# A change to a kernel

A Trainium2 kernel in raw Bass. Each change is traced through the code before it is run; then its result is given, and at the end why.

## The inputs

From the reference program:

~~~python
D_MODEL = 1024
BATCH = 1
SEQ = 256
DEPTH = 2
POOL_WINDOWS = (2, 4, 8, 16)
N_POOL_GROUPS = len(POOL_WINDOWS)
POOL_WIDTH = D_MODEL // 2
POOL_GROUP = POOL_WIDTH // N_POOL_GROUPS
RET_HEADS = 4
RET_QK_DIM = 64
RET_V_DIM = 128
RET_WIDTH = RET_HEADS * RET_V_DIM
RET_CHUNK = 128
ROPE_BASE = 10000.0
AB_SPLITS = (POOL_WIDTH,
             POOL_WIDTH + RET_HEADS * RET_QK_DIM,
             POOL_WIDTH + 2 * RET_HEADS * RET_QK_DIM,
             POOL_WIDTH + 2 * RET_HEADS * RET_QK_DIM + RET_WIDTH)
AB_IN = POOL_WIDTH + 2 * RET_HEADS * RET_QK_DIM + 2 * RET_WIDTH
AB_OUT_IN = POOL_WIDTH + RET_WIDTH
HGRN_HEADS = 8
HGRN_EXPAND = 128
HGRN_FDIM = HGRN_HEADS * HGRN_EXPAND
HGRN_V_DIM = D_MODEL // HGRN_HEADS
HGRN_CHUNK = 32
C_SPLITS = (HGRN_FDIM, 2 * HGRN_FDIM, 2 * HGRN_FDIM + D_MODEL)
C_IN = 2 * HGRN_FDIM + 2 * D_MODEL
PEER_HEADS = 8
PEER_NKEYS = 128
PEER_EXPERTS = PEER_NKEYS * PEER_NKEYS
PEER_KEY_DIM = 256
PEER_HALF = PEER_KEY_DIM // 2
def setup_inputs(seed=0):
    out = dict(first_inputs(seed))
    for name, value in second_inputs(seed + 1).items():
        if name != "x":
            out[name + "_2"] = value
    return out
def setup_inputs(seed=0):
    import zlib
    import numpy as np
    out = dict(_drawn_inputs(seed))
    spreads = {}
    factors = {'pool_scale': 3.306, 'ret_norm_g': 3.698, 'hgrn_norm_g': 4.118}
    for name, (base, spread) in spreads.items():
        noise = np.random.default_rng([zlib.crc32(name.encode()), seed]).standard_normal(out[name].shape)
        drawn = base * np.exp(spread * noise) if base else spread * noise
        out[name] = jnp.asarray(drawn.astype(out[name].dtype))
    for name, factor in factors.items():
        out[name] = (out[name] * factor).astype(out[name].dtype)
    return out
~~~

## The kernel

This version passes the check below. Parts that the changes do not touch are left out, as marked.

~~~python
from contextlib import ExitStack
import numpy as np
import concourse.bass as bass
from concourse import mybir
F32 = mybir.dt.float32
F32R = mybir.dt.float32r
BF16 = mybir.dt.bfloat16
U32 = mybir.dt.uint32
ALU = mybir.AluOpType
ACT = mybir.ActivationFunctionType
AX = mybir.AxisListType.X
P = 128
D = 1024
DC = D // P
T = 256
# ... lines 16 to 18 left out
SLOTS = 3
NEG = -3.0e38
HEADS = 8
HP = 2 * HEADS
KEYS = 128
TOPK = 16
EARLY = 80
EXP_AT = 72
SELS = HEADS * TOPK
UNROLL = 2 * SLOTS
PARTS = 3
GB = 4
BATCHES = T // GB
PER_TURN = 4
TURNS = BATCHES // PER_TURN
VREST = KEYS - SLOTS * TURNS
assert EARLY + SLOTS * TURNS == KEYS and VREST % SLOTS == 2
# ... lines 36 to 45 left out
STREAM = [("ab_in", 16, "col"), ("ab_out", 8, "row"),
          ("wq0", HP, "col"), ("u0", KEYS, "col"), ("v0", KEYS, "row"),
          ("c_in", 32, "col"), ("c_out", 8, "row"),
          ("wq1", HP, "col"), ("u1", KEYS, "col"), ("v1", KEYS, "row"),
          ("s_in", 44, "col"), ("s_out", 16, "row"),
          ("wq2", HP, "col"), ("u2", KEYS, "col"), ("v2", KEYS, "row")]
# ... lines 52 to 54 left out
class Slab:
    def __init__(self, base, turn=None):
        self.base, self.turn = base, turn
    def __add__(self, n):
        return Slab(self.base + n, self.turn)
    def __sub__(self, n):
        return Slab(self.base - n, self.turn)
    @property
    def slot(self):
        return self.base % SLOTS
    def index(self, less=0):
        n = self.base - less
        return n if self.turn is None else self.turn * SLOTS + n
    def round(self, times=1, more=0):
        n = (self.base // SLOTS) * times + more
        return n if self.turn is None else self.turn * times + n
class Steps:
    def __init__(self, eng, sem):
        self.eng, self.sem, self.n = eng, sem, 0
    def do(self, ins):
        ins.then_inc(self.sem, 1)
        self.n += 1
    def join(self):
        self.eng.wait_ge(self.sem, self.n)
class Kernel:
    def __init__(self, nc, ctx, dram, out, stages):
        self.nc, self.d, self.out = nc, dram, out
        self.stages = stages
        self.first, self.kind, self.cols_before = {}, [], [0]
        self.count = {}
        for name, n, kind in STREAM:
# ... lines 86 to 89 left out
            for _ in range(n):
                self.kind.append(kind)
                self.cols_before.append(self.cols_before[-1] + (kind == "col"))
        self.total = len(self.kind)
        def sb(name, shape, dt=F32):
            return ctx.enter_context(nc.sbuf_tensor(name, shape, dt))
        def ps(name, shape):
            return ctx.enter_context(nc.psum_tensor(name, shape, F32))
        self.sem_names = []
        def sem(name):
            self.sem_names.append(name)
            return ctx.enter_context(nc.semaphore(name))
        self.ring = [sb(f"ring{i}", [P, D]) for i in range(SLOTS)]
        self.w_hi = [sb(f"w_hi{i}", [P, D], F32R) for i in range(SLOTS)]
        self.w_lo = [sb(f"w_lo{i}", [P, D], F32R) for i in range(SLOTS)]
        self.x_hi = sb("x_hi", [P, DC, TM], F32R)
        self.x_lo = sb("x_lo", [P, DC, TM], F32R)
        self.h = sb("h_tok", [P, NT, D])
        self.big = sb("work", [P, KEYS * T])
        self.c_hi = [sb(f"c_hi{i}", [P, T], F32R) for i in range(SLOTS)]
        self.c_lo = [sb(f"c_lo{i}", [P, T], F32R) for i in range(SLOTS)]
        self.oh1_room = sb("onehot_i1", [P, 2, GB, P])
        self.oh2_room = sb("gated_onehot_i2", [P, 2, GB, P])
        room = self.oh1_room[:, :, :, :].rearrange("p j t i -> p (j t i)")
        self.oh1 = room[:, 0:GB * P].bitcast(BF16).rearrange("p (j t i) -> p j t i", j=2, t=GB)
        self.gate = room[:, GB * P:GB * P + PARTS * T // 2].bitcast(BF16).rearrange("p (n t) -> p n t", n=PARTS)
# ... lines 116 to 124 stand in the diff
        self.small = sb("small", [P, 128])
        self.col = [ps(f"col{i}", [P, 512]) for i in range(SLOTS)]
        self.misc = ps("misc", [P, 512])
        self.acc = [ps(f"acc{i}", [P, 512]) for i in range(4)]
        self.load = [sem(f"slab_loaded{i}") for i in range(SLOTS)]
        self.hi = [sem(f"hi_ready{i}") for i in range(SLOTS)]
        self.lo = [sem(f"lo_ready{i}") for i in range(SLOTS)]
        self.used = sem("slab_used")
        self.evac = sem("column_evacuated")
# ... lines 134 to 136 left out
        self.dve_step = sem("dve_step")
# ... lines 138 to 144 left out
        self.norms = self.norms_before(None)
        self.var = sem("variance_ready")
        self.sq = sem("squares_ready")
        self.std = sem("std_ready")
        self.stored = sem("output_stored")
        self.keys = sem("keys_loaded")
        self.s_full = sem("scores_full")
        self.s_evac = sem("scores_evacuated")
        self.m_ready = sem("gate_max_subtracted")
# ... lines 154 to 160 stand in the diff
        self.coef_h = sem("coef_hi_ready")
        self.mload = [sem(f"mixer_const{i}_loaded") for i in range(3)]
        self.m = {name: sem(name) for name in (
            "pool_ready", "pool_mixed", "rope_ready", "ret_scores", "ret_probs", "ret_out", "ret_y", "ret_yT",
            "y_ready",
            "c_lb", "c_lbe", "c_f", "c_logf", "c_b", "c_exps", "c_diff", "c_expdiff", "c_kout", "c_koutT", "c_ktok", "c_qk", "c_scores", "c_probs",
            "c_state_psum", "c_state", "c_out", "c_msq", "c_y", "c_yT",
            "s_conv", "s_silu", "s_xsT", "s_xtok", "s_dt", "s_dtb", "s_exps", "s_w", "s_ln", "s_a", "s_cs", "s_diff", "s_exp2", "s_xdt", "s_btokT", "s_btok", "s_cb", "s_cbm",
            "s_st", "s_state", "s_yoff", "s_yoffd", "s_am", "s_seg", "s_E", "s_P", "s_ydiag", "s_ysum", "s_gated", "s_msq", "s_y", "s_yT")}
    def cols(self, s):
        n = self.cols_before[s.base]
        return n if s.turn is None else s.turn * SLOTS + n
    def after_s(self, name):
        return "s" in self.stages and self.stages.index("s") < self.stages.index(name)
    def rows_in_slot(self, s, more=0):
        n = sum(self.kind[m] == "row" for m in range(s.slot, s.base, SLOTS)) + more
        return n if s.turn is None else s.turn + n
    def rows(self, s, more=0):
        n = s.base - self.cols_before[s.base] + more
        return n if s.turn is None else s.turn * SLOTS + n
    def norms_before(self, stage):
        n = 0
        for name in self.stages:
            if name == stage:
                return n
            n += 2 if name == "s" else 1
        return n
# ... lines 188 to 193 stand in the diff
    def next(self, sem, n=1):
        self.skip(sem, n)
        self.eng.wait_ge(sem, self.seen[sem.name])
    def skip(self, sem, n):
        self.seen[sem.name] = self.seen.get(sem.name, 0) + n
    def count(self, sem):
        return self.seen.get(sem.name, 0)
G_AT = (0, 2 * D, 4 * D)
# ... lines 202 to 204 left out
QT = EARLY * T
SCORES = QT + HP * T
KEYT = SCORES + NT * HP * KEYS
# ... lines 208 to 210 left out
assert KEYT + HP * KEYS <= KEYS * T
def view(t, at, *shape, p=P):
    n = int(np.prod(shape))
    v = t[0:p, at:at + n]
    if len(shape) == 1:
        return v
    names = "abcd"[:len(shape)]
    sizes = dict(zip(names[1:], shape[1:], strict=True))
    return v.rearrange(f"p ({' '.join(names)}) -> p {' '.join(names)}", **sizes)
class Lay:
    def __init__(self, k, at, end=KEYS * T):
        self.k, self.at, self.end = k, at, end
    def __call__(self, *shape, p=P):
        v = view(self.k.big, self.at, *shape, p=p)
        self.at += int(np.prod(shape))
        assert self.at <= self.end, (self.at, self.end)
        return v
def slab_view(k, s):
    return (k.w_hi[s.slot][:, :].rearrange("p (c n) -> p c n", c=DC),
            k.w_lo[s.slot][:, :].rearrange("p (c n) -> p c n", c=DC))
def sync_program(k, sp):
# ... lines 232 to 236 left out
    def put(name, s, n):
        if s.turn is not None or s.base >= SLOTS:
            sp.wait_ge(k.lo[s.slot], s.round())
        src = k.d[name][:, n, :] if name[0] == "v" else k.d[name][n, :, :]
        sp.dma_start(k.ring[s.slot][:, :], src).then_inc(k.load[s.slot], 16)
    def stream(name):
        first, count = k.first[name], k.count[name]
# ... lines 244 to 247 left out
        with sp.Fori(0, rounds) as i:
# ... lines 249 to 252 left out
    def row(name, dst, i, sem):
        src = k.d[name][i:i + 1, :]
        sp.dma_start(dst, src.to_broadcast([P, src.shape[1]])).then_inc(sem, 16)
    def norm_param(slot, gain, bias=None):
        row(gain[0], view(k.big, G_AT[slot], D), gain[1], k.param[slot])
        if bias:
            row(bias[0], view(k.big, G_AT[slot] + D, D), bias[1], k.param[slot])
    def load(dst, name, i):
        sp.dma_start(dst, k.d[name]).then_inc(k.mload[i], 16)
    def keys(layer):
        if k.norms_before(f"peer{layer}"):
            sp.wait_ge(k.h_ready, k.norms_before(f"peer{layer}"))
        sp.dma_start(view(k.big, KEYT, HP, KEYS), k.d["keys"][layer]).then_inc(k.keys, 16)
    def peer(layer):
        stream(f"wq{layer}")
        keys(layer)
        stream(f"u{layer}")
        stream(f"v{layer}")
        last = Slab(k.first[f"v{layer}"] + KEYS - 1)
        sp.wait_ge(k.coef[last.slot], k.rows_in_slot(last, 1))
# ... lines 273 to 315 left out
def split_rest(k, eng, s):
    eng.wait_ge(k.hi[s.slot], s.round(1, 1))
    eng.tensor_tensor(k.w_lo[s.slot][:, :], k.ring[s.slot][:, :], k.w_hi[s.slot][:, :].bitcast(F32),
                      ALU.subtract).then_inc(k.lo[s.slot], 1)
def gpsimd_program(k, pool):
    def run(name, at, rounds):
        with pool.Fori(0, rounds) as i:
            for p in range(SLOTS):
                split_rest(k, pool, Slab(k.first[name] + at + p, i))
    def run_third(name, at, rounds):
        with pool.Fori(0, rounds) as i:
# ... lines 327 to 333 left out
    def peer(layer):
        stage(f"wq{layer}", HP)
        u, v = f"u{layer}", f"v{layer}"
        stage(u, KEYS)
        run(v, 0, TURNS)
        some(v, KEYS - VREST, KEYS - VREST + 2)
        run_third(v, KEYS - VREST + 2, VREST // SLOTS)
# ... lines 341 to 346 left out
class Tensor:
    def __init__(self, k, pe):
        self.k, self.pe, self.w = k, pe, Waits(pe)
    def split_matmuls(self, out, a, b, start, stop, **kw):
        pe = self.pe
        pe.matmul(out, a[0], b[0], start=start, stop=False, **kw)
        pe.matmul(out, a[0], b[1], start=False, stop=False, **kw)
        return pe.matmul(out, a[1], b[0], start=False, stop=stop, **kw)
    def slab_ready(self, s):
        self.pe.wait_ge(self.k.lo[s.slot], s.round(1, 1))
# ... lines 357 to 360 left out
    def features(self, s, n=T):
        k = self.k
        self.bank_free(s)
        self.slab_ready(s)
        hi, lo = slab_view(k, s)
        for c in range(DC):
            ins = self.split_matmuls(k.col[s.slot][:, 0:n], (hi[:, c, :], lo[:, c, :]),
                                     (k.x_hi[:, c, 0:n], k.x_lo[:, c, 0:n]), c == 0, c == DC - 1)
        ins.then_inc(k.used, 1)
    def tokens(self, s, at=0):
# ... lines 371 to 374 left out
        for t in range(NT):
            for c in range(DC):
                cut = slice(at + t * P, at + (t + 1) * P)
                ins = self.split_matmuls(k.col[s.slot][:, t * P:(t + 1) * P],
# ... lines 379 to 381 left out
    def rows(self, s, y_hi, y_lo, start, stop):
        k = self.k
        self.slab_ready(s)
        for t in range(NT):
            for half in range(2):
                cut, n = slice(t * P, (t + 1) * P), slice(half * 512, (half + 1) * 512)
                ins = self.split_matmuls(k.acc[t * 2 + half][:, :], (y_hi[:, cut], y_lo[:, cut]),
                                         (k.w_hi[s.slot][:, n], k.w_lo[s.slot][:, n]), start, stop,
                                         skip_group_check=True)
        ins.then_inc(k.used, 1)
    def transpose_x(self, src, meta):
        k, pe = self.k, self.pe
        for b in range(4):
            for c in range(2):
                for t in range(NT):
                    ins = pe.transpose(k.acc[b][:, c * T + t * P:c * T + (t + 1) * P],
                                       src[t][:, (2 * b + c) * P:(2 * b + c + 1) * P], k.ident[:, :])
            ins.then_inc(k.xt, 1)
        if meta is not None:
            for c in range(DC):
                ins = pe.transpose(k.misc[:, c * META:(c + 1) * META], meta[:, c * P:(c + 1) * P],
                                   k.ident[0:META, 0:META])
            ins.then_inc(k.xt, 1)
    def peer(self, layer):
        k, pe, w = self.k, self.pe, self.w
        first = k.first[f"wq{layer}"]
        for n in range(HP):
            self.features(Slab(first + n))
        q = view(k.big, QT, HP, T)
        keys = view(k.big, KEYT, HP, KEYS)
        w.next(k.keys, 16)
        pe.wait_ge(k.evac, k.cols_before[first + HP])
        for t in range(NT):
            for quad in range(4):
                if t:
                    w.next(k.s_evac)
                for j in range(4):
                    hp = quad * 4 + j
                    ins = pe.matmul(k.acc[quad][:, j * KEYS:(j + 1) * KEYS], q[:, hp, t * P:(t + 1) * P],
# ... lines 421 to 423 left out
        first = k.first[f"u{layer}"]
        with pe.Fori(0, EARLY // SLOTS) as i:
            for p in range(SLOTS):
                self.features(Slab(first + p, i))
        for n in range(EARLY - EARLY % SLOTS, EARLY):
            self.features(Slab(first + n))
        w.next(k.routed, NT)
        r = Route(k)
        for t in range(NT):
            pe.transpose(k.misc[:, t * P:(t + 1) * P], r.i1[t], k.ident[:, :])
# ... lines 434 to 466 stand in the diff
        with pe.Fori(0, VREST // SLOTS) as i:
            for p in range(SLOTS):
                self.row_slab(Slab(at + 2 + p, i))
    def row_slab(self, s, start=False, stop=False):
        k = self.k
        self.pe.wait_ge(k.coef[s.slot], k.rows_in_slot(s, 1))
        self.rows(s, k.c_hi[s.slot], k.c_lo[s.slot], start, stop)
    def row_stage(self, name, count):
        for n in range(count):
            self.row_slab(Slab(self.k.first[name] + n), n == 0, n == count - 1)
# ... lines 477 to 495 left out
class Scalar:
    AHEAD = SLOTS
    def __init__(self, k, act):
        self.k, self.act, self.w = k, act, Waits(act)
        self.own = Steps(act, k.act_step)
    def split_lead(self, s):
        k, act = self.k, self.act
        if s.turn is None and s.base >= k.total:
            return
        if s.turn is not None or s.base >= SLOTS:
            act.wait_ge(k.used, s.index(SLOTS - 1))
        act.wait_ge(k.load[s.slot], s.round(16, 16))
        act.activation(k.w_hi[s.slot][:, :], k.ring[s.slot][:, :], ACT.Copy).then_inc(k.hi[s.slot], 1)
    def column(self, s, dst, func=ACT.Copy, n=T, src=None):
        k, act = self.k, self.act
        act.wait_ge(k.used, s.index(-1))
        src = k.col[s.slot][:, 0:n] if src is None else src(k.col[s.slot])
        act.activation(dst, src, func).then_inc(k.evac, 1)
        self.split_lead(s + self.AHEAD)
    def row_slabs(self, name, count):
        for n in range(count):
            self.split_lead(Slab(self.k.first[name] + n + self.AHEAD))
    def lead_x(self, meta=False):
        k, act, w = self.k, self.act, self.w
        at = META if meta else 0
        for b in range(4):
            w.next(k.xt)
            act.activation(k.x_hi[:, 2 * b:2 * b + 2, at:at + T],
                           k.acc[b][:, :].rearrange("p (c t) -> p c t", c=2), ACT.Copy).then_inc(k.xhi, 1)
        if meta:
            w.next(k.xt)
            act.activation(k.x_hi[:, :, 0:META], k.misc[:, 0:DC * META].rearrange("p (c t) -> p c t", c=DC),
                           ACT.Copy).then_inc(k.xhi, 1)
# ... lines 529 to 533 left out
    def rms(self, srcs, ready=None):
# ... lines 535 to 537 left out
        for n, src in enumerate(srcs):
            rows = src.shape[0]
# ... lines 540 to 547 left out
    def peer(self, layer):
        k, act, w = self.k, self.act, self.w
        first = k.first[f"wq{layer}"]
# ... lines 551 to 553 left out
        scores = view(k.big, SCORES, NT, HP * KEYS)
        for t in range(NT):
            for quad in range(4):
                w.next(k.s_full)
                act.activation(scores[:, t, quad * 512:(quad + 1) * 512], k.acc[quad][:, :], ACT.Copy)\
                   .then_inc(k.s_evac, 1)
        first = k.first[f"u{layer}"]
        act_of = view(k.big, 0, KEYS, T)
        def expert(n, s):
            self.column(s, act_of[:, n, :], ACT.Gelu)
        with act.Fori(0, EXP_AT // UNROLL) as i:
            for p in range(UNROLL):
                expert(i * UNROLL + p, Slab(first + p, i * 2))
        r = Route(k)
        for t in range(NT):
            w.next(k.m_ready)
            act.activation(r.gate[t], r.gate[t], ACT.Exp).then_inc(k.e_ready, 1)
# ... lines 571 to 587 stand in the diff
        self.gate = [lay(SELS) for _ in range(NT)]
        self.i1 = [lay(SELS) for _ in range(NT)]
        self.i2 = [lay(SELS) for _ in range(NT)]
        self.top = lay(HP, TOPK)
        self.itop = lay(HP, TOPK).bitcast(U32)
        self.itop_f = lay(HP, TOPK)
        self.pos = lay(HEADS, TOPK).bitcast(U32)
        self.half = lay(HEADS, TOPK).bitcast(U32)
        self.half_f = lay(SELS)
        self.sums = [lay(HEADS) for _ in range(NT)]
class Vector:
    def __init__(self, k, dve):
        self.k, self.dve, self.w = k, dve, Waits(dve)
        self.own = Steps(dve, k.dve_step)
    def rest_x(self, meta=False):
        k, dve, w = self.k, self.dve, self.w
        at = META if meta else 0
        for b in range(4):
            w.next(k.xhi)
            cut = (slice(None), slice(2 * b, 2 * b + 2), slice(at, at + T))
            dve.tensor_tensor(k.x_lo[cut], k.acc[b][:, :].rearrange("p (c t) -> p c t", c=2),
                              k.x_hi[cut].bitcast(F32), ALU.subtract).then_inc(k.x_ready, 1)
        if meta:
            w.next(k.xhi)
            dve.tensor_tensor(k.x_lo[:, :, 0:META], k.misc[:, 0:DC * META].rearrange("p (c t) -> p c t", c=DC),
                              k.x_hi[:, :, 0:META].bitcast(F32), ALU.subtract).then_inc(k.x_ready, 1)
    def add_residual(self, last, alpha, ready=None):
        k, dve = self.k, self.dve
        ready = k.summed if ready is None else ready
        dve.wait_ge(k.used, last + 1)
        for t in range(NT):
            for half in range(2):
                part = k.h[:, t, half * 512:(half + 1) * 512]
                ins = dve.scalar_tensor_tensor(part, part, alpha, k.acc[t * 2 + half][:, :], ALU.mult, ALU.add)
# ... lines 622 to 628 left out
    def layer_norm(self, slot):
        k, dve, own = self.k, self.dve, self.own
# ... lines 631 to 641 left out
        for t in range(NT):
            own.do(dve.tensor_scalar(k.h[:, t, :], k.h[:, t, :], mean_var[:, t, 0:1], k.small[:, 12 + t:13 + t],
                                     ALU.subtract, ALU.mult))
        own.join()
        self.w.next(k.param[slot], 32)
        gain, bias = view(k.big, G_AT[slot], D), view(k.big, G_AT[slot] + D, D)
# ... lines 648 to 650 left out
        for t in range(NT):
            ins = dve.tensor_tensor(k.h[:, t, :], k.h[:, t, :], bias, ALU.add)
        ins.then_inc(k.h_ready, 1)
        self.w.next(k.h_ready)
    def rms_norm(self, slot, meta=None):
        k, dve, own = self.k, self.dve, self.own
# ... lines 657 to 661 left out
        self.w.next(k.param[slot], 16)
        gain = view(k.big, G_AT[slot], D)
# ... lines 664 to 671 left out
    def coef(self, src, s):
        k, dve = self.k, self.dve
        dve.wait_ge(k.used, s.index(SLOTS - 1))
        dve.tensor_copy(k.c_hi[s.slot][:, :], src).then_inc(k.coef_h, 1)
        dve.wait_ge(k.coef_h, k.rows(s, 1))
        dve.tensor_tensor(k.c_lo[s.slot][:, :], src, k.c_hi[s.slot][:, :].bitcast(F32),
                          ALU.subtract).then_inc(k.coef[s.slot], 1)
    def top16(self, rows, top, index):
        dve, own = self.dve, self.own
# ... lines 681 to 695 left out
    def route(self, t):
        k, dve, own = self.k, self.dve, self.own
        r = Route(k)
        scores = view(k.big, SCORES, NT, HP, KEYS)
# ... lines 700 to 703 left out
        shape = [P, HEADS, TOPK, TOPK]
        own.do(dve.tensor_tensor(cand.rearrange("p h (a b) -> p h a b", a=TOPK),
                                 halves[:, :, 0, :].unsqueeze(3).to_broadcast(shape),
                                 halves[:, :, 1, :].unsqueeze(2).to_broadcast(shape), ALU.add))
        own.join()
        best = r.gate[t].rearrange("p (h k) -> p h k", h=HEADS)
# ... lines 710 to 712 left out
        dve.tensor_tensor(best, best, r.sums[t].unsqueeze(2).to_broadcast([P, HEADS, TOPK]), ALU.subtract)\
# ... lines 714 to 716 left out
        for half, dst in enumerate((r.i1[t], r.i2[t])):
# ... lines 718 to 724 left out
            own.do(dve.tensor_tensor(pick.rearrange("p h k a -> p (h k) a"),
                                     r.half_f.unsqueeze(2).to_broadcast([P, SELS, TOPK]),
                                     k.iota[:, 0:TOPK].unsqueeze(1).to_broadcast([P, SELS, TOPK]), ALU.is_equal))
            own.join()
            own.do(dve.tensor_tensor(pick, pick, places[:, :, half, :].unsqueeze(2).to_broadcast(shape), ALU.mult))
# ... lines 730 to 732 left out
    def peer(self, layer):
        k, dve, w, own = self.k, self.dve, self.w, self.own
# ... lines 735 to 737 left out
            self.route(t)
        for t in range(NT):
            w.next(k.e_ready)
            gate = r.gate[t].rearrange("p (h k) -> p h k", h=HEADS)
            own.do(dve.tensor_reduce(r.sums[t], gate, AX, ALU.add))
            own.join()
            own.do(dve.reciprocal(r.sums[t], r.sums[t]))
            own.join()
            dve.tensor_tensor(gate, gate, r.sums[t].unsqueeze(2).to_broadcast([P, HEADS, TOPK]), ALU.mult)\
               .then_inc(k.routed, 1)
        w.next(k.rt)
        own.do(dve.tensor_copy(k.i1[:, :], k.misc[:, 0:T]))
        own.do(dve.tensor_copy(k.i2[:, :], k.acc[0][:, T:2 * T]))
        rest = k.acc[0][:, 0:T]
        for n in range(PARTS):
# ... lines 753 to 816 stand in the diff
                    split_rest(k, dve, Slab(first + at + 2 + p, i))
                self.coef(experts[:, i * SLOTS + (at + 2 + p), :], Slab(first + at + 2 + p, i))
        if layer < 2:
            self.add_residual(k.first[f"v{layer}"] + KEYS - 1, DN_ALPHA)
        else:
            self.add_residual(k.first[f"v{layer}"] + KEYS - 1, 1.0, k.rms_in)
def vector_program(k, dve):
    e = Vector(k, dve)
# ... lines 825 to 827 left out
    e.own.do(dve.tensor_copy(k.iota_b[:, :], k.iota[:, :]))
# ... lines 829 to 844 left out
def scalar_program(k, act):
    e = Scalar(k, act)
    tiles = [k.h[:, t, :] for t in range(NT)]
    for s in range(Scalar.AHEAD):
        e.split_lead(Slab(s))
# ... lines 850 to 867 left out
class MixAB:
# ... lines 869 to 871 left out
    def __init__(self, k):
# ... lines 873 to 881 left out
        self.win = [lay(POOLG, self.PAD + T) for _ in range(2)]
        self.pooled = lay(POOLG, T)
        self.x = [lay(2, T) for _ in range(2)]
        self.prod = [lay(2, T) for _ in range(4)]
        self.rot = [lay(2, T) for _ in range(2)]
# ... lines 887 to 894 left out
    def tensor(self, e):
        k, pe, w = self.k, e.pe, e.w
        m = k.m
        first = k.first["ab_in"]
        for n in range(8):
            e.features(Slab(first + n))
# ... lines 901 to 905 left out
        for g in range(POOLG):
            ins = pe.matmul((k.misc, k.col[2])[g // 2][:, g % 2 * T:(g % 2 + 1) * T], self.pool_w[:, g, :],
# ... lines 908 to 910 left out
        for h in range(RH):
            rows = slice(h * self.HALF, (h + 1) * self.HALF)
            for src, to, out in ((0, slice(0, T), slice(0, T)), (1, slice(P, T), slice(T, T + P))):
                for half in range(2):
                    r = self.rot[half]
                    ins = pe.matmul(k.acc[h][:, out], r[rows, 1, src * P:(src + 1) * P], r[rows, 0, to],
                                    start=half == 0, stop=half == 1)
            ins.then_inc(m["ret_scores"], 1)
        for h in range(RH):
            w.next(m["ret_probs"])
            cut = slice(h * P, (h + 1) * P)
            pe.matmul(k.col[0][:, cut], self.probs[:, h, 0:P], self.v[:, 0, cut], start=True, stop=True)
            pe.matmul(k.col[1][:, cut], self.probs[:, h, P:2 * P], self.v[:, 0, cut], start=True, stop=False)
            ins = pe.matmul(k.col[1][:, cut], self.probs[:, h, 2 * P:], self.v[:, 1, cut], start=False, stop=True)
        ins.then_inc(m["ret_out"], 1)
        w.next(m["ret_y"])
        for j in range(4):
            for t in range(NT):
                ins = pe.transpose((k.misc, k.col[2])[j // 2][:, j % 2 * T + t * P:j % 2 * T + (t + 1) * P],
# ... lines 930 to 933 left out
    def scalar(self, e):
        k, act, w = self.k, e.act, e.w
        first = k.first["ab_in"]
# ... lines 937 to 947 left out
        for b in range(2):
            w.next(k.m["ret_yT"])
            act.activation(self.y[:, 4 + 2 * b:6 + 2 * b, :],
                           (k.misc, k.col[2])[b][:, :].rearrange("p (c t) -> p c t", c=2), ACT.Copy)\
               .then_inc(k.m["y_ready"], 1)
    def vector(self, e):
        k, dve, w, own = self.k, e.dve, e.w, e.own
        m = k.m
        first = k.first["ab_in"]
# ... lines 957 to 971 left out
        dve.tensor_tensor(self.pooled, self.pooled, self.u[:, :, self.PAD:], ALU.subtract)\
           .then_inc(m["pool_ready"], 1)
        dve.wait_ge(k.evac, first + 8)
        for n, (half, table) in enumerate(((0, self.cos), (1, self.sin), (1, self.cos), (0, self.sin))):
            own.do(dve.tensor_tensor(self.prod[n], self.x[half], table.unsqueeze(1).to_broadcast([P, 2, T]),
                                     ALU.mult))
        own.join()
        own.do(dve.tensor_tensor(self.rot[0], self.prod[0], self.prod[1], ALU.subtract))
        dve.tensor_tensor(self.rot[1], self.prod[2], self.prod[3], ALU.add).then_inc(m["rope_ready"], 1)
        w.next(m["pool_mixed"])
        for g in range(POOLG):
            own.do(dve.tensor_scalar(self.y[:, g, :], (k.misc, k.col[2])[g // 2][:, g % 2 * T:(g % 2 + 1) * T],
                                     self.pool_scale[:, g:g + 1], None, ALU.mult))
        for h in range(RH):
            w.next(m["ret_scores"])
            dve.tensor_tensor(self.probs[:, h, :], k.acc[h][:, 0:3 * P], self.decay[:, h, :], ALU.mult)\
               .then_inc(m["ret_probs"], 1)
        dve.wait_ge(k.evac, first + 16)
        own.do(dve.tensor_tensor(self.g, self.g, self.gain.unsqueeze(1).to_broadcast([P, NT, RH * P]), ALU.mult))
        w.next(m["ret_out"])
        for t in range(NT):
            for h in range(RH):
                own.do(dve.bn_stats(self.stats[:, t, h, :], k.col[t][:, h * P:(h + 1) * P]))
# ... lines 995 to 1010 left out
        first = k.first["ab_out"]
# ... lines 1012 to 1015 left out
class MixC:
# ... lines 1017 to 1019 left out
        self.banks = [*k.col, k.misc]
# ... lines 1021 to 1048 left out
        first = k.first["c_in"]
# ... lines 1050 to 1098 left out
    def scalar(self, e):
        k, act, w = self.k, e.act, e.w
        m = k.m
        first = k.first["c_in"]
# ... lines 1103 to 1114 left out
        act.activation(self.f, self.b, ACT.Exp, scale=-1.0).then_inc(m["c_exps"], 1)
# ... lines 1116 to 1134 left out
        for b in range(4):
            w.next(m["c_yT"])
            act.activation(self.yT[:, 2 * b:2 * b + 2, :], self.banks[b][:, :].rearrange("p (c t) -> p c t", c=2),
                           ACT.Copy).then_inc(m["y_ready"], 1)
    def vector(self, e):
        k, dve, w, own = self.k, e.dve, e.w, e.own
        m = k.m
        before = k.cols_before[k.first["c_in"]]
# ... lines 1143 to 1157 left out
        dve.wait_ge(k.evac, before + 8)
# ... lines 1159 to 1170 left out
        last = self.b_last.rearrange("p h n -> p (h n)")
# ... lines 1172 to 1176 left out
        dve.wait_ge(k.evac, before + 16)
# ... lines 1178 to 1181 left out
        for b in range(4):
            w.next(m["c_scores"])
            t, h = divmod(4 * b, CH)
            dve.copy_predicated(self.probs[:, t, h:h + 4, :], self.causal.unsqueeze(1).to_broadcast([P, 4, P]),
                                self.banks[b][:, :].rearrange("p (h c) -> p h c", h=4)).then_inc(m["c_probs"], 1)
# ... lines 1187 to 1198 left out
        dve.wait_ge(k.evac, before + 32)
# ... lines 1200 to 1212 left out
        first = k.first["c_out"]
# ... lines 1214 to 1217 left out
class MixS:
    XS = SW // P
    CONVS = XS + 2 * SG
    TAPS, SC_TAPS = 4, 3
# ... lines 1222 to 1228 left out
        self.banks = [*k.col, k.misc]
# ... lines 1230 to 1235 left out
        self.after = lay(P)
# ... lines 1237 to 1252 left out
        at = low.at
# ... lines 1254 to 1273 left out
    def tensor(self, e):
        k, pe, w = self.k, e.pe, e.w
        m = k.m
        first = k.first["s_in"]
# ... lines 1278 to 1295 left out
        for n in range(self.CONVS):
# ... lines 1297 to 1299 left out
            if n == 4:
                w.next(m["s_a"])
                for t in (0, 1, self.M):
                    _, rows = self.tile(t)
# ... lines 1304 to 1322 left out
        for t in range(NT):
            cut, _ = self.tile(t)
# ... lines 1325 to 1330 left out
        for t, source in ((0, self.M), (1, 0)):
            _, rows = self.tile(source)
# ... lines 1333 to 1341 left out
            cut, _ = self.tile(t)
# ... lines 1343 to 1374 left out
        banks = [*self.banks, k.acc[0], k.acc[1]]
# ... lines 1376 to 1383 left out
    def scalar(self, e):
        k, act, w = self.k, e.act, e.w
        m = k.m
        first = k.first["s_in"]
# ... lines 1388 to 1397 left out
        for n in range(self.CONVS):
# ... lines 1399 to 1403 left out
            if n == 1:
                w.next(m["s_dtb"])
                act.activation(self.a_log, self.a_log, ACT.Exp).then_inc(m["s_exps"], 1)
                act.activation(self.t[1], self.t[0], ACT.Exp, scale=-1.0).then_inc(m["s_exps"], 1)
# ... lines 1408 to 1422 left out
        for b, t in enumerate((0, self.M)):
            w.next(m["s_btokT"])
            _, rows = self.tile(t)
            act.activation(self.btok[0:rows, b, :], k.acc[b][0:rows, :], ACT.Copy).then_inc(m["s_btok"], 1)
# ... lines 1427 to 1441 left out
        banks = [*self.banks, k.acc[0], k.acc[1]]
        for b in range(6):
            w.next(m["s_yT"])
            act.activation(self.yT[:, 2 * b:2 * b + 2, :], banks[b][:, :].rearrange("p (c t) -> p c t", c=2),
                           ACT.Copy).then_inc(m["y_ready"], 1)
# ... lines 1447 to 1450 left out
    def vector(self, e):
        k, dve, w, own = self.k, e.dve, e.w, e.own
        m = k.m
        before = k.cols_before[k.first["s_in"]]
# ... lines 1455 to 1461 left out
        def part(out, t):
# ... lines 1463 to 1472 left out
        def conv(n):
            dve.wait_ge(k.evac, before + n + 1)
# ... lines 1475 to 1477 left out
            last = self.TAPS - 1
# ... lines 1479 to 1548 left out
        dve.wait_ge(k.evac, before + self.CONVS + 3 * self.SC)
# ... lines 1550 to 1563 left out
        for t in range(NT):
            w.next(m["s_cb"])
            dve.tensor_tensor(self.cb[:, t, :, :], k.acc[2 + t][:, :].rearrange("p (g l) -> p g l", g=SG),
                              self.tri.unsqueeze(1).to_broadcast([P, SG, P]), ALU.mult).then_inc(m["s_cbm"], 1)
# ... lines 1568 to 1619 left out
        dve.wait_ge(k.evac, before + k.count["s_in"])
# ... lines 1621 to 1633 left out
        first = k.first["s_out"]
# ... lines 1635 to 1639 left out
def build(nc, dram, out, stages):
    with ExitStack() as ctx:
# ... lines 1642 to 1644 left out
        def _(sp):
            sync_program(k, sp)
        @block.gpsimd
        def _(pool):
            gpsimd_program(k, pool)
        @block.scalar
        def _(act):
            scalar_program(k, act)
        @block.tensor
        def _(pe):
            tensor_program(k, pe)
        @block.vector
        def _(dve):
# ... lines 1658 to 1735 left out
~~~

## The check

Each version is built for the chip and then run in the instruction-level simulator with its race detector on. The run must end, and the outputs must be finite and agree with the reference within bounds. A version can fail by a data race, a semaphore race, a deadlock, NaN or inf, wrong values, a read of memory that it has not written, or a refusal by the build. The simulator fills memory that was never written with NaN and refuses most reads of bytes that still belong to an earlier tile. The race detector takes semaphore waits and drains, with what follows from them, as order. Queue order serves between TensorE's matmuls and transposes, except in the row-tile case below; on another engine it does not order a compute instruction's write after an earlier compute instruction's read, whatever the distance. It also counts as data races, when nothing orders them, two engines on one PSUM bank and 32-partition quadrant, reads included; two matmuls from different row tiles of one tiling mode into one bank and quadrant; and two Pool instructions in which different Q7 cores both read or both write the same 16 partitions, the cores being counted from each operand's start partition. A wait on an engine's compute instruction covers its earlier compute instructions. Most reads of SBUF or PSUM bytes last written under another tensor's name are refused, padding included.

## Change 1, to the kernel above

~~~diff
--- before.py
+++ after.py
@@ -116,9 +116,10 @@
         room = self.oh2_room[:, :, :, :].rearrange("p j t i -> p (j t i)")
         self.oh2 = room[:, 0:GB * PARTS * EARLY].bitcast(BF16)\
             .rearrange("p (j t n i) -> p j t n i", j=2, t=GB, n=PARTS)
+        self.rest = room[:, 0:T]
         self.i1 = sb("i1", [P, T], BF16)
+        self.neg_i1 = sb("neg_i1", [P, T])
         self.i2 = sb("i2", [P, T])
-        self.rest = sb("gate_rest", [P, T])
         self.ident = sb("ident", [P, P])
         self.iota = sb("iota", [P, P])
         self.iota_b = sb("iota_bf16", [P, P], BF16)
@@ -154,7 +155,10 @@
         self.e_ready = sem("gate_exp_ready")
         self.routed = sem("routed")
         self.rt = sem("routing_transposed")
-        self.oh_ready = sem("onehots_ready")
+        self.i1_ready = sem("neg_i1_ready")
+        self.oh_ready = sem("vector_onehots_ready")
+        self.oh1_abs = sem("onehot_distance")
+        self.oh1_ready = sem("scalar_onehot_ready")
         self.g_full = sem("gate_matrix_full")
         self.g_used = sem("gate_matrix_used")
         self.coef = [sem(f"coef_ready{i}") for i in range(SLOTS)]
@@ -188,6 +192,15 @@
     def gates_before(self, layer, late):
         peers = sum(name[:4] == "peer" for name in self.stages[:self.stages.index(f"peer{layer}")])
         return (2 * peers + late) * BATCHES
+    def scalar_onehots(self, layer, late, turn, j):
+        before = self.gates_before(layer, 0) // 2 + self.gates_before(layer, 0) // 4
+        if late:
+            return turn * PER_TURN + (BATCHES // 2 + before + j + 1)
+        return turn * 2 + (before + (j + 1) // 2)
+    def gate_pass(self, layer, late):
+        if late:
+            return [*self.col, self.misc], EARLY, KEYS - EARLY, self.gates_before(layer, 1)
+        return self.acc, 0, EARLY, self.gates_before(layer, 0)
 class Waits:
     def __init__(self, eng):
         self.eng, self.seen = eng, {}
@@ -434,33 +447,32 @@
             pe.transpose(k.acc[0][:, t * P:(t + 1) * P], r.gate[t], k.ident[:, :])
             ins = pe.transpose(k.acc[0][:, T + t * P:T + (t + 1) * P], r.i2[t], k.ident[:, :])
         ins.then_inc(k.rt, 1)
-        def gates(b, j, banks, width, g0, wait=True):
-            pe.wait_ge(k.oh_ready, b + (g0 + 1))
+        def gates(i, j, late, wait=True):
+            banks, _, width, g0 = k.gate_pass(layer, late)
+            pe.wait_ge(k.oh_ready, i * PER_TURN + (g0 + j + 1))
+            if late or j % 2:
+                pe.wait_ge(k.oh1_ready, k.scalar_onehots(layer, late, i, j))
             if wait:
-                pe.wait_ge(k.g_used, b + (g0 - PER_TURN + 1))
+                pe.wait_ge(k.g_used, i * PER_TURN + (g0 + j - PER_TURN + 1))
             for t in range(GB):
                 for n in range(PARTS):
                     ins = pe.matmul(banks[j][:, t * width:(t + 1) * width], k.oh1[:, j % 2, t, :],
                                     k.oh2[:, j % 2, t, n, 0:width], start=n == 0, stop=n == PARTS - 1)
             ins.then_inc(k.g_full, 1)
-        def turn(slab, batch, *args, **kw):
+        def turn(i, slab, *args, **kw):
             for p in range(SLOTS):
                 slab(p)
-                gates(batch + p, p, *args, **kw)
-            gates(batch + SLOTS, SLOTS, *args, **kw)
-        g0 = k.gates_before(layer, 0)
-        early = (k.acc, EARLY, g0)
-        turn(lambda p: self.features(Slab(first + EARLY + p)), 0, *early, wait=False)
+                gates(i, p, *args, **kw)
+            gates(i, SLOTS, *args, **kw)
+        turn(0, lambda p: self.features(Slab(first + EARLY + p)), False, wait=False)
         with pe.Fori(0, TURNS - 1) as i:
-            turn(lambda p: self.features(Slab(first + EARLY + SLOTS + p, i)), i * PER_TURN + PER_TURN, *early)
+            turn(i + 1, lambda p: self.features(Slab(first + EARLY + SLOTS + p, i)), False)
         first = k.first[f"v{layer}"]
-        g0 = k.gates_before(layer, 1)
         pe.wait_ge(k.evac, k.cols_before[first])
-        pe.wait_ge(k.g_used, g0)
-        late = ([*k.col, k.misc], KEYS - EARLY, g0)
-        turn(lambda p: self.row_slab(Slab(first + p), start=p == 0), 0, *late, wait=False)
+        pe.wait_ge(k.g_used, k.gates_before(layer, 1))
+        turn(0, lambda p: self.row_slab(Slab(first + p), start=p == 0), True, wait=False)
         with pe.Fori(0, TURNS - 1) as i:
-            turn(lambda p: self.row_slab(Slab(first + SLOTS + p, i)), i * PER_TURN + PER_TURN, *late)
+            turn(i + 1, lambda p: self.row_slab(Slab(first + SLOTS + p, i)), True)
         at = first + KEYS - VREST
         for n in range(2):
             self.row_slab(Slab(at + n))
@@ -571,17 +583,50 @@
         for n in range(EXP_AT, EARLY):
             expert(n, Slab(first + n))
         w.next(k.rt)
-        with act.Fori(0, TURNS // 2) as i:
-            for p in range(UNROLL):
-                expert(i * UNROLL + (EARLY + p), Slab(first + EARLY + p, i * 2))
-        first = k.first[f"v{layer}"]
+        act.activation(k.neg_i1[:, :], k.misc[:, 0:T], ACT.Copy, scale=-1.0).then_inc(k.i1_ready, 1)
+        w.next(k.i1_ready)
+        def onehots(i, j, late, wait=True):
+            g0 = k.gates_before(layer, late)
+            if wait:
+                act.wait_ge(k.g_full, i * PER_TURN + (g0 + j - 1))
+            for t in range(GB):
+                at = bass.ds(i * PER_TURN * GB + (j * GB + t), 1)
+                act.activation(k.oh1[:, j % 2, t, :], k.iota_b[:, :], ACT.Abs, bias=k.neg_i1[:, at])\
+                   .then_inc(k.oh1_abs, 1)
+            act.wait_ge(k.oh1_abs, (k.scalar_onehots(layer, late, i, j)) * GB)
+            act.activation(k.oh1[:, j % 2, :, :], k.oh1[:, j % 2, :, :], ACT.Relu, bias=1.0, scale=-1.0)\
+               .then_inc(k.oh1_ready, 1)
+        def early(i, slab, wait=True):
+            for p in range(SLOTS):
+                expert(i * SLOTS + (EARLY + p), slab(p))
+                if p < 2:
+                    onehots(i, 2 * p + 1, 0, wait or p > 0)
+        early(0, lambda p: Slab(first + EARLY + p), wait=k.gates_before(layer, 0) > 0)
+        with act.Fori(0, TURNS - 1) as i:
+            early(i + 1, lambda p: Slab(first + EARLY + SLOTS + p, i))
+        first = k.first[f"v{layer}"] + self.AHEAD
+        onehots(0, 0, 1)
+        def late(i, slab, last=False):
+            self.split_lead(slab(0))
+            onehots(i, 1, 1)
+            onehots(i, 2, 1)
+            self.split_lead(slab(1))
+            onehots(i, 3, 1)
+            self.split_lead(slab(2))
+            if not last:
+                onehots(i + 1, 0, 1)
+        with act.Fori(0, TURNS - 1) as i:
+            late(i, lambda p: Slab(first + p, i))
+        last = first + (TURNS - 1) * SLOTS
+        late(TURNS - 1, lambda p: Slab(last + p), last=True)
+        at = first + KEYS - VREST
         for n in range(2):
-            self.split_lead(Slab(first + n + self.AHEAD))
-        with act.Fori(0, (KEYS - 2) // SLOTS - 1) as i:
+            self.split_lead(Slab(at + n))
+        with act.Fori(0, VREST // SLOTS - 1) as i:
             for p in range(SLOTS):
-                self.split_lead(Slab(first + 2 + self.AHEAD + p, i))
+                self.split_lead(Slab(at + 2 + p, i))
         for n in range(KEYS - SLOTS, KEYS):
-            self.split_lead(Slab(first + n + self.AHEAD))
+            self.split_lead(Slab(first + n))
 class Route:
     def __init__(self, k):
         lay = Lay(k, ROUTE)
@@ -753,64 +798,66 @@
             own.do(dve.tensor_copy(k.gate[:, n, :], rest))
             own.join()
             if n + 1 < PARTS:
-                own.do(dve.tensor_tensor(k.rest[:, :], rest, k.gate[:, n, :], ALU.subtract))
+                own.do(dve.tensor_tensor(k.rest, rest, k.gate[:, n, :], ALU.subtract))
                 own.join()
-                rest = k.rest[:, :]
+                rest = k.rest
         experts = view(k.big, 0, KEYS, T)
-        early = k.acc, 0, EARLY, k.gates_before(layer, 0)
-        late = [*k.col, k.misc], EARLY, KEYS - EARLY, k.gates_before(layer, 1)
         all_iota = k.iota_b[:, :].unsqueeze(1).to_broadcast([P, GB, P])
-        def onehots(b, j, banks, at, width, g0, wait=True):
+        def onehots(i, j, late, wait=True):
+            _, at, width, g0 = k.gate_pass(layer, late)
             if wait:
-                dve.wait_ge(k.g_full, b + (g0 - 1))
-            i1 = k.i1[:, bass.ds(b * GB, GB)].unsqueeze(2).to_broadcast([P, GB, P])
-            dve.tensor_tensor(k.oh1[:, j % 2, :, :], all_iota, i1, ALU.is_equal)
+                dve.wait_ge(k.g_full, i * PER_TURN + (g0 + j - 1))
+            slot, token = j % 2, i * PER_TURN * GB + j * GB
+            if not late and j % 2 == 0:
+                i1 = k.i1[:, bass.ds(token, GB)].unsqueeze(2).to_broadcast([P, GB, P])
+                dve.tensor_tensor(k.oh1[:, slot, :, :], all_iota, i1, ALU.is_equal)
+            shape = [P, PARTS, width]
             for t in range(GB):
-                sel = bass.ds(b * GB + t, 1)
-                shape = [P, PARTS, width]
-                ins = dve.scalar_tensor_tensor(k.oh2[:, j % 2, t, :, 0:width],
+                sel = bass.ds(token + t, 1)
+                ins = dve.scalar_tensor_tensor(k.oh2[:, slot, t, :, 0:width],
                                                k.iota_b[:, at:at + width].unsqueeze(1).to_broadcast(shape),
                                                k.i2[:, sel], k.gate[:, :, sel].to_broadcast(shape),
                                                ALU.is_equal, ALU.mult)
             ins.then_inc(k.oh_ready, 1)
-        def weigh(b, j, banks, at, width, g0):
-            dve.wait_ge(k.g_full, b + (g0 + 1))
-            part = experts[:, at:at + width, bass.ds(b * GB, GB)]
+        def weigh(i, j, late):
+            banks, at, width, g0 = k.gate_pass(layer, late)
+            dve.wait_ge(k.g_full, i * PER_TURN + (g0 + j + 1))
+            part = experts[:, at:at + width, bass.ds(i * PER_TURN * GB + j * GB, GB)]
             dve.tensor_tensor(part, part, banks[j][:, 0:GB * width].rearrange("p (t i) -> p i t", t=GB), ALU.mult)\
                .then_inc(k.g_used, 1)
         for j in range(2):
-            onehots(j, j, *early, wait=early[-1] > 0)
+            onehots(0, j, False, wait=k.gates_before(layer, 0) > 0)
         dve.wait_ge(k.evac, k.cols_before[k.first[f"u{layer}"] + EARLY])
         with dve.Fori(0, TURNS - 1) as i:
             for j in range(PER_TURN):
-                weigh(i * PER_TURN + j, j, *early)
-                onehots(i * PER_TURN + (j + 2), j, *early)
-        last = BATCHES - PER_TURN
+                weigh(i, j, False)
+                onehots(i, j + 2, False)
+        last = TURNS - 1
         for j in range(PER_TURN):
-            weigh(last + j, j, *early)
+            weigh(last, j, False)
             if j < 2:
-                onehots(last + j + 2, j, *early)
+                onehots(last, j + 2, False)
             else:
-                onehots(j - 2, j, *late)
-        dve.wait_ge(k.g_used, late[-1])
+                onehots(0, j - 2, True)
+        dve.wait_ge(k.g_used, k.gates_before(layer, 1))
         first = k.first[f"v{layer}"]
         for n in range(2):
             self.coef(experts[:, n, :], Slab(first + n))
         dve.wait_ge(k.evac, k.cols_before[first])
         with dve.Fori(0, TURNS - 1) as i:
             for j in range(PER_TURN):
-                weigh(i * PER_TURN + j, j, *late)
-                onehots(i * PER_TURN + (j + 2), j, *late)
+                weigh(i, j, True)
+                onehots(i, j + 2, True)
                 if j < SLOTS:
                     self.coef(experts[:, i * SLOTS + (j + 2), :], Slab(first + 2 + j, i))
         at = KEYS - VREST
         for j in range(PER_TURN):
-            weigh(last + j, j, *late)
+            weigh(last, j, True)
             if j < 2:
-                onehots(last + j + 2, j, *late)
+                onehots(last, j + 2, True)
             if j < SLOTS:
                 self.coef(experts[:, at - 1 + j, :], Slab(first + at - 1 + j))
-        dve.wait_ge(k.g_used, late[-1] + BATCHES)
+        dve.wait_ge(k.g_used, k.gates_before(layer, 1) + BATCHES)
         with dve.Fori(0, VREST // SLOTS) as i:
             for p in range(SLOTS):
                 if p < 2:
~~~

### Trace

1. Hunks in order.
 - `k.rest` becomes columns 0:T (256 fp32) of `gated_onehot_i2`. `neg_i1` [P, 256] fp32 is new, so SBUF use is level.
 - New semaphores are `i1_ready`, `oh1_abs` and `oh1_ready`; `oh_ready` is kept under another label.
 - Helpers `scalar_onehots` and `gate_pass` are added.
 - PE `gates` also waits on `oh1_ready` for late batches and odd early ones. Its waits on `oh_ready` and `g_used` are re-indexed.
 - ACT reads `misc[:, 0:T]` into `neg_i1`, then builds `oh1` by Abs and Relu. Its `split_lead` calls are regrouped.
 - DVE builds `oh1` only for even early batches, and still builds all of `oh2`.

2. Does `rest` clobber live bytes? `oh2` spans 4*3*80 = 960 fp32 of the 1024 in its room; `gate` is in the other room at 512..896. For n=0 and n=1, DVE writes `k.rest` and calls `own.join()`. The last read, the copy to `gate[:, 2, :]`, is followed by `own.join()` before any `onehots`. The bytes keep one tensor name. In a later layer, the previous `oh2` readers on PE ended before DVE's wait for `gates_before(layer, 1) + BATCHES` on `g_used`. This reuse is ordered.

3. Do the `oh1_ready` counts match? Layer 0 has before = 0.
 - Early turn 0, j=1 gives 0 + (2//2) = 1; j=3 gives 2. Turn 15, j=3 gives 32.
 - Late turn 0, j=0 gives 32+0+1 = 33. Turn 15, j=3 gives 60+36 = 96.
 - Layer 1 has before = 128//2 + 128//4 = 96, which continues the count.
 - `oh1_abs` rises by four per batch and is awaited at count*4 before Relu reads in place. Each Relu waits for its own batch's four Abs writes.

4. Is slot reuse safe? ACT waits `g_full >= i*4 + g0 + j - 1`. For turn 0, j=3 that is g0+2, so batch 1 is complete. A middle case, turn 7, j=1, waits g0+28, so batch 27 (slot 1) is complete. The first late build, `onehots(0, 0, 1)`, waits for 63, meaning batches 0..62; batch 62 was the last slot 0 user, and DVE's write of it preceded those matmuls through `oh_ready`. ACT's in-place Relu precedes PE through `oh1_ready`. Thus the old bytes are released before each new Abs.

5. Can early turns deadlock? PE order is feature 0, gates 0, feature 1, gates 1, feature 2, gates 2, gates 3. ACT order is expert 0, one-hot 1, expert 1, one-hot 3, expert 2. One-hot 1 needs only the preceding turn's batch 3. Expert 1 needs feature 1, which PE issues before gates 1. One-hot 3 needs batch 1, whose one-hot ACT has already built. Gates 3 then has its operand. No cycle appears among these lines.

6. Can late turns deadlock? ACT builds one-hot 0 first, then waits in `split_lead(slab(0))` for row slab 0, which PE issues before gates 0. One-hots 1 and 2 need the preceding batch 3 and current batch 0. `split_lead(slab(1))` needs row slab 1, ahead of gates 1. One-hot 3 needs batch 1; `split_lead(slab(2))` needs row slab 2. The next turn's one-hot 0 needs batch 2. The final turn omits it. DVE waits for `g_full` batch j in `weigh` and then prepares j+2, which this order supports.

7. Are all V slabs still split? Relative to `first` with AHEAD, turns cover 0..47. `at` is 48, two singles cover 48 and 49, 25 trips of three cover 50..124, and the tail covers 125..127. That totals 128, each once.

8. Are the new operands legal? `neg_i1` slices are [P, 1] fp32 biases in SBUF. ScalarE may read PSUM `misc`, and its outputs here are in SBUF. The values -i1, |iota-i1| and relu(1-|d|) are small integers, exact in bf16, giving 1 at a match and 0 elsewhere. How an immediate bias of 1.0 is materialised is not printed; nothing shown makes it a fault.

9. Who touches `misc` right after the transposes? PE writes i1 transposed into `misc[:, t*P:(t+1)*P]` and ends the group with `ins.then_inc(k.rt, 1)`. ACT runs:
 `w.next(k.rt)`
 `act.activation(k.neg_i1[:, :], k.misc[:, 0:T], ACT.Copy, scale=-1.0)`
 DVE runs:
 `w.next(k.rt)`
 `own.do(dve.tensor_copy(k.i1[:, :], k.misc[:, 0:T]))`
 Both read all 128 partitions of the same PSUM bank. Before the change only DVE read these transposed columns; ACT took the same wait and continued with column evacuation from `k.col`.

10. Does some wait order those two reads? ACT's `i1_ready` increment is awaited only by ACT, in `w.next(k.i1_ready)`, after its read. DVE never waits for it. DVE's copy increments `dve_step` through `own.do`; ACT waits on no DVE signal between `rt` and its copy. `routed` and `e_ready` both precede `rt`, so they cannot order accesses after it. The first later link goes DVE one-hots, `oh_ready`, PE, `used`, ACT, and reaches ACT after its read. In the other direction, ACT's signals for experts 72..79 precede its `misc` read. The reads are concurrent.

11. Does both being reads excuse it? The Trainium skill's PSUM page says two engines on the same bank and quadrant at once collide, reads against reads included, with ScalarE-read against VectorE-read measured as an error. The check counts that pair as a data race too. PE waits for `routed` before transposing, and ACT has nothing left before `rt` but experts whose features PE issued earlier, so both engines are typically parked on the same increment and start together.

12. Are there other bank conflicts? DVE's second copy and `rest` read `acc[0]`, which ACT leaves alone here. Late PE writes to `misc` follow the `g_used` wait and early `oh1_ready` counts, so both copies are behind them.

13. Weighing: the counts, slot reuse, slab coverage and queue progress hold on the printed lines. The unordered ACT and DVE reads of `misc` occur in the first PEER layer on every schedule, before any value could go wrong. The forecast is a data race by PSUM bank conflict.

Verdict before the run: it fails with a data race (chance of passing: 4 in 100).

### Result

The version failed with a data race.

~~~text
PsumBankConflict: PSUM bank conflict (core 0): Activation READ(misc) and the earlier DVE READ(misc) both use PSUM bank 3, partitions 0-31, and nothing orders them: the earlier instruction is DVE instruction #377 and engine Activation is only synchronized with DVE instructions through #376.
Prior Instruction I-12522 : DVE TensorCopy wait:S[routing_transposed]>=1 out=[dt.bfloat16@i1_set:[[256, 128], [1, 256]]] in=[dt.float32@misc_set:[[512, 128], [1, 256]]]  update:S[dve_step]++1
Current Instruction I-1385 : ACT Activation wait:S[routing_transposed]>=1 out=[dt.float32@neg_i1_set:[[256, 128], [1, 256]]] in=[dt.float32@misc_set:[[512, 128], [1, 256]], 0, -1, 0] func=ActivationFunctionType.Copy  update:S[neg_i1_ready]++1
~~~

## Trying a fix

Steps 9 to 11 found this: DVE instruction #377 copies `misc` to `i1` while Activation, synchronized only through #376, reads it into `neg_i1`, in bank 3. A repair can order the reads; a DVE wait on the existing `i1_ready` does that.

~~~diff
--- before.py
+++ after.py
@@ -792,4 +792,5 @@
                .then_inc(k.routed, 1)
         w.next(k.rt)
+        w.next(k.i1_ready)
         own.do(dve.tensor_copy(k.i1[:, :], k.misc[:, 0:T]))
         own.do(dve.tensor_copy(k.i2[:, :], k.acc[0][:, T:2 * T]))
~~~

`i1_ready` rises once per PEER layer when ACT's `misc` read completes, and DVE's `w.next` counts one per layer, so the DVE copy follows it. Before that signal ACT needs only `rt` and experts whose features PE already issued, none waiting on this DVE copy, so no cycle appears. The remaining risk is a second fault hidden behind the first, in the ScalarE one-hots or left-out lines; the counts and slot waits recount cleanly. Chance of passing: 86 in 100.

The patched version passed the check.

The run confirms that the DVE wait on `i1_ready` orders the two reads under the check; the patched version was not run on a chip. The patch cures the fault and keeps the whole change. Its cost is that DVE's copies now wait until ACT has passed its experts up to 79 and finished its read: the `i2` copy from `k.acc[0]` waits too, though it could stand before the wait. Making ACT wait for DVE's copy would be another place.

## Why change 1 failed

The deciding rule is that two engines on one PSUM bank and quadrant conflict even when both read; the check states it, and the Trainium skill's PSUM page agrees. Before the change, DVE was the only reader of these transposed columns. A chip is at risk too: when such reads overlap, the page reports a hardware error and mostly wrong data. This kernel on a chip is not run.

The trace in hindsight. The forecast before the first run was right, and steps 9 to 11 decided it. Recounted: early `oh1_ready` ends at 32 and late at 96, the first late build waits for 63, and V slabs cover 0..47, 48 and 49, 50..124, 125..127, which is 128. Step 8 left open how the immediate bias of 1.0 is supplied; the patched version keeps that line, as it keeps the counts, slot reuse and queue order of steps 2 to 7, so these doubts are settled for the simulator only.

To carry over. When a change gives a second engine any access to a PSUM bank and quadrant, a read included, check that a wait or a chain of waits orders it against the other engine's accesses there, whichever columns they touch. A shared wait on the producer does not order two readers.
